# A change to a kernel

A Trainium2 kernel in raw Bass for eight cores. Each change is traced through the code before it is run; then its result is given, and at the end why.

## The inputs

From the reference program:

~~~python
D_MODEL = 1024
BATCH = 8
SEQ = 2048
DEPTH = 4
CHUNK = 64
Q_BLOCK = 128
EPS = 1e-6
NEG_INF = -1e30
FOX_HEADS = 8
FOX_HEAD_DIM = 64
FOX_WIDTH = FOX_HEADS * FOX_HEAD_DIM
CONV_WIDTH = D_MODEL - FOX_WIDTH
CONV_TAPS = 3
FOX_GATE_BIAS_MEAN = 2.0
AB_IN_COLS = 3 * FOX_WIDTH + FOX_HEADS + 3 * CONV_WIDTH
HGRN_HEADS = 8
HGRN_HEAD_DIM = D_MODEL // HGRN_HEADS
HGRN_WIDTH = HGRN_HEADS * HGRN_HEAD_DIM
C_IN_COLS = 4 * HGRN_WIDTH
FFN_HIDDEN = -(-8 * D_MODEL // (3 * 256)) * 256
N_AB_LAYERS = (DEPTH + 1) // 2
N_C_LAYERS = DEPTH // 2
kernel_name = "hybrid_fox_shortconv_hgrn2_trunk"
def setup_inputs(seed: int = 0) -> dict:
    key = jax.random.key(seed)
    ks = jax.random.split(key, 14)
    f32 = jnp.float32
    def w(k, shape, fan_in):
        return jax.random.normal(k, shape, f32) * (fan_in ** -0.5)
    def gain(k, shape):
        return 1.0 + 0.02 * jax.random.normal(k, shape, f32)
    return {
        "x": jax.random.normal(ks[0], (BATCH, SEQ, D_MODEL), f32),
        "norm_mix": gain(ks[1], (DEPTH, D_MODEL)),
        "norm_ffn": gain(ks[2], (DEPTH, D_MODEL)),
        "final_norm": gain(ks[3], (D_MODEL,)),
        "ab_w_in": w(ks[4], (N_AB_LAYERS, D_MODEL, AB_IN_COLS), D_MODEL),
        "fox_f_bias": FOX_GATE_BIAS_MEAN + 0.5 * jax.random.normal(ks[5], (N_AB_LAYERS, FOX_HEADS), f32),
        "conv_w": w(ks[6], (N_AB_LAYERS, CONV_TAPS, CONV_WIDTH), CONV_TAPS),
        "ab_w_out": w(ks[7], (N_AB_LAYERS, D_MODEL, D_MODEL), D_MODEL),
        "c_w_in": w(ks[8], (N_C_LAYERS, D_MODEL, C_IN_COLS), D_MODEL),
        "c_lower_bounds": 0.5 * jax.random.normal(ks[9], (N_C_LAYERS, HGRN_WIDTH), f32),
        "c_head_norm": gain(ks[10], (N_C_LAYERS, HGRN_WIDTH)),
        "c_w_out": w(ks[11], (N_C_LAYERS, HGRN_WIDTH, D_MODEL), HGRN_WIDTH),
        "ffn_w_in": w(ks[12], (DEPTH, D_MODEL, 2 * FFN_HIDDEN), D_MODEL),
        "ffn_w_out": w(ks[13], (DEPTH, FFN_HIDDEN, D_MODEL), FFN_HIDDEN),
    }
~~~

## The kernel

This version passes the check below. Parts that the changes do not touch are left out, as marked.

~~~python
import contextlib
import numpy as np
import concourse.bass as bass
import concourse.mybir as mybir
from concourse.bass_utils import run_bass_kernel_spmd
F32 = mybir.dt.float32
BF16 = mybir.dt.bfloat16
AF = mybir.ActivationFunctionType
ALU = mybir.AluOpType
S = 2048
D = 1024
NKC = 8
# ... lines 13 to 36 left out
K_ONES = 128
# ... lines 38 to 61 left out
        self.res = list(res)
class Tracker:
# ... lines 64 to 70 left out
    def _wait(self, eng, reads, writes):
# ... lines 72 to 77 left out
        for so, v in deps.items():
            if so is eng and eng.skip_self:
                continue
            if eng.waited.get(so, 0) >= v:
# ... lines 82 to 84 left out
    def op(self, eng, fn, reads=(), writes=()):
        if self.plan:
            return
        self._wait(eng, reads, writes)
        inst = fn()
        eng.cnt += 1
        inst.then_inc(eng.sem, 1)
        for r in reads:
            r.readers[eng] = eng.cnt
        for w in writes:
            w.writers[eng] = eng.cnt
    def dma(self, q, so, fn, reads=(), writes=()):
# ... lines 97 to 99 left out
        inst = fn()
# ... lines 101 to 106 left out
def flat_res(*items):
    out = []
    for it in items:
        if isinstance(it, Res):
            out.append(it)
        elif isinstance(it, Buf):
            out.extend(it.res)
        else:
            for x in it:
                out.extend(flat_res(x))
    return out
def build(layers, final, n_ab, n_c, n_ffn, comps=("mix", "ffn")):
    nc = bass.Bass("TRN2", target_bir_lowering=False)
    es = contextlib.ExitStack()
    T = Tracker()
# ... lines 122 to 140 left out
    with es:
        def sb(name, shape, dt):
            return es.enter_context(nc.sbuf_tensor(name, list(shape), dt))
# ... lines 144 to 150 left out
        hmid = sb("hmid", [128, 16], F32)
        gsc = sb("gsc", [128, 2, 3, 16], F32)
        ps = es.enter_context(nc.psum_tensor("ps", [128, 8, 512], F32))
        psf = ps[:, :, :].rearrange("p b c -> p (b c)")
        PE = Eng(nc, es, "pe", nc.tensor, skip_self=True)
        ACT = Eng(nc, es, "act", nc.scalar)
        DVE = Eng(nc, es, "dve", nc.vector)
# ... lines 158 to 173 left out
        bank = [Res(f"bank{i}") for i in range(8)]
        ring_res = [Res(f"ring{i}") for i in range(RING_BYTES // GRAN)]
        small_res = Res("small")
        deriv_res = Res("deriv")
        cst_res = Res("cst")
        hmid_res = Res("hmid")
# ... lines 180 to 192 left out
        onesb = cst[:, K_ONES:K_ONES + 128]
# ... lines 194 to 198 left out
        class WStream:
# ... lines 200 to 220 left out
            def _pump(self):
                while self.i_issue < len(self.plan):
                    key, src, a, b = self.plan[self.i_issue]
# ... lines 224 to 233 left out
                    dst = ring[:, off // 2:off // 2 + a * b]
                    res = ring_res[off // GRAN:(off + nb) // GRAN]
                    k = i % RING_SEMS
                    T.dma(POOL, ring_sems[k], lambda: nc.gpsimd.dma_start(out=dst, in_=src),
# ... lines 238 to 241 left out
            def get(self, key, src, a, b):
                if T.plan:
                    self.plan.append((key, src, a, b))
                    bf = Buf(ring[:, 0:a * b].rearrange("p (a b) -> p a b", a=a), [ring_res[0]])
                    bf.widx = -1
                    return bf
                i = self.i_get
                self.i_get += 1
                assert self.plan[i][0] == key, (self.plan[i][0], key)
                if i not in self.slots:
                    self._pump()
                return self.slots.pop(i)
# ... lines 254 to 263 left out
        def proj_fm(w, c0, m, banks):
            for kc in range(NKC):
                def fn():
                    inst = None
                    for tt in range(4):
                        inst = nc.tensor.matmul(ps[0:m, banks[tt], :], lhsT=w.ap[:, kc, c0:c0 + m],
                                                rhs=hT[:, kc, tt * 512:(tt + 1) * 512],
                                                start=(kc == 0), stop=(kc == NKC - 1))
                    return inst
                T.op(PE, fn, reads=flat_res(w, h_res[kc]), writes=[bank[b] for b in banks])
        def proj_tile(w, c0, m, b, t):
            def fn():
                inst = None
                for kc in range(NKC):
                    inst = nc.tensor.matmul(ps[0:m, b, :], lhsT=w.ap[:, kc, c0:c0 + m],
                                            rhs=hT[:, kc, t * 512:(t + 1) * 512],
                                            start=(kc == 0), stop=(kc == NKC - 1))
                return inst
            T.op(PE, fn, reads=flat_res(w, ht_res[t]), writes=[bank[b]])
        class Norm:
# ... lines 284 to 295 left out
            def ss(self, t, c):
# ... lines 297 to 304 left out
                if c == NKC - 1:
                    rs = self.rs[t % 2]
# ... lines 307 to 311 left out
            def apply(self, n=NKC):
                while self.todo and n:
                    n -= 1
                    t, c = self.todo.pop(0)
                    sl = slice(t * 512, (t + 1) * 512)
                    rs = self.rs[t % 2]
                    fin = self.gcol == C_GFIN
                    dst = xT if fin else hT
# ... lines 320 to 325 left out
            def store(self, t, c=0, n=NKC):
                sl = slice(t * 512, (t + 1) * 512)
# ... lines 328 to 330 left out
        class Ready:
            def __init__(self):
                self.left = []
            def need(self, t):
                while self.left and self.left[0][0] <= t:
                    self.left.pop(0)[1]()
            def hint(self):
                if len(self.left) == 1:
                    self.left.pop(0)[1]()
        def first_norm(gcol):
# ... lines 341 to 346 left out
            rd = Ready()
            rd.left = [(t, lambda t=t: tile(t)) for t in range(4)]
            return rd
        class OutProj:
# ... lines 351 to 355 left out
            def step(self, banks):
                t, dc = divmod(self.i, NKC)
                b = banks[self.nb % len(banks)]
                self.nb += 1
                w = self.w[dc // 2]
                cs = slice((dc % 2) * 128, (dc % 2) * 128 + 128)
                nk = self.nk
                parts = [(0, nk)] if dc else [(0, nk - 1), (nk - 1, nk)]
                for j0, j1 in parts:
                    rr = [self.rhs(j, t) for j in range(j0, j1)]
                    def fn():
                        inst = None
                        for j in range(j0, j1):
                            inst = nc.tensor.matmul(ps[:, b, :], lhsT=w.ap[:, j, cs], rhs=rr[j - j0].ap,
                                                    start=(j == 0), stop=(j == nk - 1))
                        return inst
                    T.op(PE, fn, reads=flat_res(w, rr), writes=[bank[b]])
                sl = slice(t * 512, (t + 1) * 512)
                T.op(DVE, lambda: nc.vector.tensor_tensor(out=xT[:, dc, sl], in0=xT[:, dc, sl], in1=ps[:, b, :], op=ALU.add),
                     reads=[bank[b], x_res[dc][t]], writes=[x_res[dc][t]])
                self.nm.square(t, dc)
                self.nm.apply(1)
                if self.i >= 2:
                    self.nm.ss(*divmod(self.i - 2, NKC))
                self.i += 1
            def run(self, banks):
                while self.i < 32:
                    self.step(banks)
                rd = Ready()
                def tail():
                    self.nm.apply()
                    self.nm.ss(3, 6)
                    self.nm.ss(3, 7)
                    self.nm.apply()
                rd.left = [(3, tail)]
                return rd
        def load_wout(units, src):
            out = []
            for dcp in range(4):
                bf = ubuf(units[dcp], 1, shape=("p (a b) -> p a b", dict(a=8)))
                dst = ubuf(units[dcp], 1)
                s_ = src(dcp)
                T.dma(POOL, sem_wo[dcp], lambda: nc.gpsimd.dma_start(out=dst.ap, in_=s_), writes=dst.res)
                out.append(bf)
            return out
        def ffn(gl, fi, rd, gnext):
# ... lines 402 to 405 left out
            for hc in range(NHC):
# ... lines 407 to 437 left out
                if hc == n0 - 1:
                    for dcp in range(4):
                        wo = W.get(("ffn_out", gl, dcp), ffn_out_d[fi, dcp][:, 0:n0 * 256], n0, 256)
                        for dcl in range(2):
                            dc = dcp * 2 + dcl
                            b0 = 4 * dcl
                            for j in range(n0):
                                a = ubuf(j, 1)
                                def fn():
                                    inst = None
                                    for tt in range(4):
                                        inst = nc.tensor.matmul(ps[:, b0 + tt, :], lhsT=wo.ap[:, j, dcl * 128:(dcl + 1) * 128],
                                                                rhs=a.ap[:, tt * 512:(tt + 1) * 512],
                                                                start=(j == 0), stop=(j == n0 - 1))
                                    return inst
# ... lines 453 to 459 left out
        def fox_layer(gl, ai, rd, gnext):
# ... lines 461 to 480 left out
            T.op(ACT, lambda: nc.scalar.activation(out=v4(F0.ap), in_=ps[0:8, 0:4, :], func=AF.Exp,
                                                   scale=-1.0, bias=nfb),
# ... lines 483 to 493 left out
            T.op(DVE, lambda: nc.vector.tensor_tensor(out=F1.ap, in0=F0.ap, in1=chl.ap[:, 1, :], op=ALU.subtract),
# ... lines 495 to 502 left out
            for j in range(4):
# ... lines 504 to 508 left out
                else:
                    wcx = W.get(("ab_conv_cx", gl, j), ab_cx_d[ai, j], NKC, 256)
# ... lines 511 to 515 left out
                T.op(DVE, lambda: nc.vector.tensor_tensor(out=v4(Zb.ap[:, 2:S + 2]), in0=v4(T0.ap),
                                                          in1=ps[:, b0:b0 + 4, :], op=ALU.mult),
                     reads=flat_res(T0, bank[b0:b0 + 4]), writes=Zb.res)
                wb = W.get(("ab_conv_b", gl, j), ab_cb_d[ai, j], NKC, 128)
# ... lines 520 to 522 left out
                T.op(DVE, lambda: nc.vector.tensor_scalar(out=Yb.ap, in0=Zb.ap[:, 0:S], scalar1=cw(0), scalar2=None,
                                                          op0=ALU.mult),
                     reads=flat_res(Zb, small_res), writes=Yb.res)
                T.op(DVE, lambda: nc.vector.scalar_tensor_tensor(out=Yb.ap, in0=Zb.ap[:, 1:S + 1], scalar=cw(1),
                                                                 in1=Yb.ap, op0=ALU.mult, op1=ALU.add),
                     reads=flat_res(Zb, Yb, small_res), writes=Yb.res)
                T.op(DVE, lambda: nc.vector.scalar_tensor_tensor(out=Yb.ap, in0=Zb.ap[:, 2:S + 2], scalar=cw(2),
                                                                 in1=Yb.ap, op0=ALU.mult, op1=ALU.add),
                     reads=flat_res(Zb, Yb, small_res), writes=Yb.res)
                T.op(DVE, lambda: nc.vector.tensor_tensor(out=v4(bout[j].ap), in0=v4(Yb.ap), in1=ps[:, a0:a0 + 4, :],
                                                          op=ALU.mult),
# ... lines 534 to 544 left out
            def pair_fillers(g):
                s2 = (g % 2) * 2
                watt = W.get(("ab_att", gl, g), ab_att_d[ai, g], NKC, 384)
                fl = []
                for which, c0, dst in ((0, 0, qaug), (1, 128, kaug)):
                    for half in range(2):
                        for kc in range(NKC):
                            def fn(kc=kc, half=half, c0=c0):
                                def mm():
                                    inst = None
                                    for t2 in range(2):
                                        tt = half * 2 + t2
                                        inst = nc.tensor.matmul(ps[:, 5 + t2, :], lhsT=watt.ap[:, kc, c0:c0 + 128],
                                                                rhs=hT[:, kc, tt * 512:(tt + 1) * 512],
                                                                start=(kc == 0), stop=(kc == NKC - 1))
                                    return inst
                                T.op(PE, mm, reads=flat_res(watt, h_res[kc]), writes=bank[5:7])
                            fl.append(fn)
                        for hh in range(2):
                            def fe(hh=hh, half=half, which=which, dst=dst):
                                o = dst[s2 + hh].ap[0:64, half * 1024:(half + 1) * 1024].rearrange("p (a b) -> p a b", a=2)
                                i_ = ps[hh * 64:hh * 64 + 64, 5:7, :]
                                if which == 0:
                                    T.op(DVE, lambda: nc.vector.tensor_scalar(out=o, in0=i_, scalar1=0.125, scalar2=None,
                                                                              op0=ALU.mult),
                                         reads=bank[5:7], writes=dst[s2 + hh].res)
                                else:
                                    T.op(DVE, lambda: nc.vector.tensor_copy(out=o, in_=i_),
                                         reads=bank[5:7], writes=dst[s2 + hh].res)
                            fl.append(fe)
                for qd in range(4):
                    for t4 in range(4):
                        def fv(qd=qd, t4=t4):
# ... lines 578 to 586 left out
                            T.op(PE, mm, reads=flat_res(watt, h_res), writes=[bank[7]])
                        fl.append(fv)
                    for hh in range(2):
# ... lines 590 to 594 left out
                        fl.append(fve)
                for hh in range(2):
# ... lines 597 to 604 left out
                    fl.append(fr)
                fl.append(lambda: W.release(watt))
                return fl
            steps = []
            for qt in range(4):
                for j in range(4 * qt + 4):
                    r = j - 4 * qt
                    steps.append((qt, j, 128 * r if r > 0 else 0, r >= 0))
            for f in pair_fillers(0):
                f()
            for g in range(4):
# ... lines 616 to 618 left out
                for hh in range(2):
# ... lines 620 to 622 left out
                    def emit_s(si):
                        qt, j, off, diag = steps[si]
                        sbk = sbanks[si % 3]
                        def fn():
                            inst = nc.tensor.matmul(ps[:, sbk, off:512], lhsT=kaug[i].ap[0:70, j * 128:(j + 1) * 128],
                                                    rhs=qaug[i].ap[0:70, qt * 512 + off:(qt + 1) * 512],
                                                    start=True, stop=(not diag))
                            if diag:
                                inst = nc.tensor.matmul(ps[:, sbk, off:off + 128], lhsT=ident, rhs=maskneg,
                                                        start=False, stop=True)
                            return inst
                        T.op(PE, fn, reads=flat_res(kaug[i], qaug[i], cst_res), writes=[bank[sbk]])
                    def emit_norm(qt):
                        ob = 3 + qt % 2
                        T.op(ACT, lambda: nc.scalar.activation(out=rb.ap, in_=ps[64:128, ob, :], func=AF.Ln),
                             reads=[bank[ob]], writes=rb.res)
                        T.op(ACT, lambda: nc.scalar.activation(out=rb.ap, in_=rb.ap, func=AF.Exp, scale=-1.0),
                             reads=rb.res, writes=rb.res)
                        T.op(DVE, lambda: nc.vector.tensor_tensor(
                            out=aout[h // 2].ap[(h % 2) * 64:(h % 2) * 64 + 64, qt * 512:(qt + 1) * 512],
                            in0=ps[0:64, ob, :], in1=rb.ap, op=ALU.mult),
                            reads=flat_res(bank[ob], rb), writes=aout[h // 2].res)
                    emit_s(0)
                    emit_s(1)
                    for si, (qt, j, off, diag) in enumerate(steps):
# ... lines 648 to 651 left out
                        ob = 3 + qt % 2
                        T.op(ACT, lambda: nc.scalar.activation(out=pt.ap[:, off:512], in_=ps[:, sbk, off:512],
                                                               func=AF.Exp),
# ... lines 655 to 657 left out
                        T.op(PE, lambda: nc.tensor.matmul(ps[:, ob, off:512], lhsT=vaug[i].ap[:, j, :],
                                                          rhs=pt.ap[:, off:512], start=(j == 0), stop=(j == 4 * qt + 3)),
                             reads=flat_res(pt, vaug[i]), writes=[bank[ob]])
# ... lines 661 to 663 left out
                        if j == 4 * qt + 3:
                            deferred.append((2, qt))
                    for _, q in deferred:
                        emit_norm(q)
                for f in fillers:
                    f()
            rhs = lambda j, t: abuf((17 + j if j < 4 else 9 + j) * 4096 + t * 1024, 1024)
            op = OutProj(wout, 8, rhs, gnext, [6, 7], 8)
            return op.run([0, 1, 2, 3, 4, 5])
        def hgrn_layer(gl, ci, rd, gnext):
# ... lines 674 to 689 stand in the diff
            Wb = [abuf(W0 + i * 512, 512, F32) for i in range(4)]
            SB = [abuf(SB0 + i * 256, 256) for i in range(8)]
            b7bf = psf[:, 7 * 512:7 * 512 + 256].bitcast(BF16)
            pend = []
            nbank = [0]
            def pump(fl):
                if fl:
                    mm, evac = fl.pop(0)
                    b = nbank[0] % 3
                    nbank[0] += 1
                    mm(b)
                    pend.append((evac, b))
                    if len(pend) > 1:
                        e, eb = pend.pop(0)
                        e(eb)
            def flush():
                while pend:
                    e, eb = pend.pop(0)
                    e(eb)
            def proj_items(key, src, h, evac):
                w = W.get((key, gl, h), src, NKC, 128)
                fl = []
                for q in range(4):
                    def mm(b, q=q):
                        def fn():
                            inst = None
                            for kc in range(NKC):
                                inst = nc.tensor.matmul(ps[:, b, :], lhsT=w.ap[:, kc, :],
                                                        rhs=hT[:, kc, q * 512:(q + 1) * 512],
                                                        start=(kc == 0), stop=(kc == NKC - 1))
                            return inst
                        T.op(PE, fn, reads=flat_res(w, h_res), writes=[bank[b]])
                        if q == 3:
                            W.release(w)
                    fl.append((mm, lambda b, q=q: evac(b, q)))
                return fl
            def f_items(h):
                def evac(b, q):
                    dst = quarter(AB0, q, 1, F32)
                    T.op(ACT, lambda: nc.scalar.activation(out=dst.ap, in_=ps[:, b, :], func=AF.Sigmoid),
                         reads=[bank[b]], writes=dst.res)
                return proj_items("c_f", c_f_d[ci, h], h, evac)
            def g_items(h):
                def evac(b, q):
                    dst = G(h, q)
                    T.op(ACT, lambda: nc.scalar.activation(out=dst.ap, in_=ps[:, b, :], func=AF.Silu),
                         reads=[bank[b]], writes=dst.res)
                return proj_items("c_g", c_g_d[ci, h], h, evac)
            def q_items(h):
                noml = deriv[:, DV_NOML + gj * 8 + h:DV_NOML + gj * 8 + h + 1]
                def evac(b, q):
                    dst = QT(h, q)
                    e = quarter(BB0, q, 1, F32)
                    T.op(DVE, lambda: nc.vector.scalar_tensor_tensor(out=dst.ap, in0=ps[:, b, :], scalar=noml,
                                                                     in1=e.ap, op0=ALU.mult, op1=ALU.mult),
                         reads=flat_res(bank[b], e, deriv_res), writes=dst.res)
                return proj_items("c_q", c_q_d[ci, h], h, evac)
            def v_items(pair, part, parts):
                n = 8 // parts
                w = W.get(("c_v", gl, pair, part), c_v_d[ci, pair], NKC, 256)
                fl = []
                for i in range(n):
                    t2 = part * n + i
                    def mm(b, t2=t2, i=i):
                        def fn():
                            inst = None
                            for k in range(2):
                                o = ps[:, b, :].rearrange("p (a k e) -> p a k e", a=2, k=2)[:, :, k, :]
                                tt = 2 * t2 + k
                                for kc in range(NKC):
                                    inst = nc.tensor.matmul(o, lhsT=hT[:, kc, tt * 128:(tt + 1) * 128],
                                                            rhs=w.ap[:, kc, :].rearrange("p (a e) -> p a e", a=2),
                                                            start=(kc == 0), stop=(kc == NKC - 1))
                            return inst
                        T.op(PE, fn, reads=flat_res(w, h_res), writes=[bank[b]])
                        if i == n - 1:
                            W.release(w)
                    def evac(b, t2=t2):
                        o = Uf[:, 2 * pair * 2048:(2 * pair + 2) * 2048].rearrange("p (a x) -> p a x", a=2)[
                            :, :, t2 * 256:(t2 + 1) * 256]
                        res = [r for a in range(2) for r in abuf((2 * pair + a) * 4096 + t2 * 512, 512).res]
                        T.op(ACT, lambda: nc.scalar.copy(out=o, in_=ps[:, b, :].rearrange("p (a x) -> p a x", a=2)),
# ... lines 772 to 782 stand in the diff
                init = 0.0 if half == 0 else CB.ap[:, 1023:1024]
# ... lines 784 to 811 stand in the diff
                                                                 op0=ALU.add, op1=ALU.mult),
# ... lines 813 to 819 stand in the diff
                    in1=gsc[:, h % 2, 0, 4 * q:4 * q + n].rearrange("p (c o) -> p c o", o=1).broadcast_to([128, n, 128]),
# ... lines 821 to 827 stand in the diff
                    for i in range(n):
                        inst = nc.tensor.transpose(b7bf[:, i * 128:(i + 1) * 128], ke.ap[:, i * 128:(i + 1) * 128], ident)
                    return inst
                T.op(PE, fnt, reads=flat_res(ke, cst_res), writes=[bank[7]])
                def fna():
                    inst = None
                    for i in range(4):
                        c0 = i * 128
                        nc.tensor.matmul(ps[0:64, 5, c0:c0 + 128], lhsT=kt.ap[:, c0:c0 + 64],
                                         rhs=qt.ap[:, c0:c0 + 128], start=True, stop=True)
                        inst = nc.tensor.matmul(ps[64:128, 5, c0 + 64:c0 + 128], lhsT=kt.ap[:, c0 + 64:c0 + 128],
# ... lines 839 to 845 stand in the diff
                T.op(DVE, lambda: nc.vector.tensor_tensor(
                    out=v4(dm.ap), in0=v4(ps[:, 5, :]),
# ... lines 848 to 854 stand in the diff
                    for i in range(n):
                        inst = nc.tensor.matmul(ps[:, 6, i * 128:(i + 1) * 128], lhsT=kd.ap[:, i * 128:(i + 1) * 128],
                                                rhs=v.ap[:, i * 128:(i + 1) * 128], start=True, stop=True)
                    return inst
                T.op(PE, fn, reads=flat_res(kd, v), writes=[bank[6]])
                for i in range(n):
                    c = 4 * q + i
                    u = ps[:, 6, i * 128:(i + 1) * 128]
                    sn, sp = Wb[c % 4], Wb[(c - 1) % 4]
                    gr = gsc_res[h % 2]
                    if c == 0:
                        T.op(DVE, lambda: nc.vector.tensor_copy(out=sn.ap, in_=u), reads=[bank[6]], writes=sn.res)
                    else:
                        b12 = gsc[:, h % 2, 2, c - 1:c]
                        T.op(DVE, lambda: nc.vector.scalar_tensor_tensor(out=sn.ap, in0=sp.ap, scalar=b12, in1=u,
                                                                         op0=ALU.mult, op1=ALU.add),
                             reads=flat_res(sp, gr, bank[6]), writes=sn.res)
                    b1 = gsc[:, h % 2, 1, c:c + 1]
                    sbn = SB[(c + 1) % 8]
                    T.op(ACT, lambda: nc.scalar.activation(out=sbn.ap, in_=sn.ap, func=AF.Copy, scale=b1),
# ... lines 875 to 1027 stand in the diff
            T.dma(SP, sem_misc, lambda: nc.sync.dma_start(out=small[:, :], in_=small_d[:, :]), writes=[small_res])
            T.dma(POOL, sem_cst, lambda: nc.gpsimd.dma_start(out=cst[:, :], in_=const_d[:, :]), writes=[cst_res])
            for t in range(4):
                for k in range(2):
                    T.dma(SP, sem_xc[2 * t + k], lambda: nc.sync.dma_start(
                        out=xT[:, 4 * k:4 * k + 4, t * 512:(t + 1) * 512],
                        in_=xT_d[k * 512:(k + 1) * 512, t * 512:(t + 1) * 512].rearrange("(a p) s -> p a s", p=128)),
                        writes=[x_res[c][t] for c in range(4 * k, 4 * k + 4)])
            T.op(DVE, lambda: nc.vector.memset(deriv[:, :], 0.0), writes=[deriv_res])
            T.op(DVE, lambda: nc.vector.memset(deriv[:, NDERIV - 1:NDERIV], EPS), writes=[deriv_res])
            T.op(DVE, lambda: nc.vector.memset(deriv[:, NDERIV - 2:NDERIV - 1], 1.0), writes=[deriv_res])
            T.op(DVE, lambda: nc.vector.tensor_tensor(out=deriv[:, DV_LB + 8:DV_LB + 16], in0=small[:, C_CLB + 8:C_CLB + 16],
                                                      in1=small[:, C_CLB:C_CLB + 8], op=ALU.subtract),
                 reads=[small_res, deriv_res], writes=[deriv_res])
            T.op(ACT, lambda: nc.scalar.activation(out=deriv[:, DV_LB + 8:DV_LB + 16], in_=deriv[:, DV_LB + 8:DV_LB + 16],
                                                   func=AF.Sigmoid),
                 reads=[deriv_res], writes=[deriv_res])
            T.op(DVE, lambda: nc.vector.tensor_scalar(out=deriv[:, DV_OML:DV_OML + 16], in0=deriv[:, DV_LB:DV_LB + 16],
                                                      scalar1=-1.0, scalar2=1.0, op0=ALU.mult, op1=ALU.add),
                 reads=[deriv_res], writes=[deriv_res])
            T.op(DVE, lambda: nc.vector.tensor_scalar(out=deriv[:, DV_NOML:DV_NOML + 16], in0=deriv[:, DV_LB:DV_LB + 16],
                                                      scalar1=1.0, scalar2=-1.0, op0=ALU.mult, op1=ALU.add),
                 reads=[deriv_res], writes=[deriv_res])
            T.op(DVE, lambda: nc.vector.tensor_scalar(out=deriv[:, DV_NFB:DV_NFB + 2], in0=small[:, C_FBIAS:C_FBIAS + 2],
                                                      scalar1=-1.0, scalar2=None, op0=ALU.mult),
                 reads=[small_res, deriv_res], writes=[deriv_res])
        def body():
            stages = []
            for (gl, mi, fi) in layers:
                if "mix" in comps:
                    stages.append((hgrn_layer if gl % 2 else fox_layer, gl, mi, C_GMIX + gl * 8))
                if "ffn" in comps:
                    stages.append((ffn, gl, fi, C_GFFN + gl * 8))
            gnext = [s[3] for s in stages[1:]] + [C_GFIN if final else None]
            rd = first_norm(stages[0][3])
            for (fn, gl, i, _), gn in zip(stages, gnext):
                rd = fn(gl, i, rd, gn)
            rd.need(3)
            if not T.plan:
                nc.sync.wait_ge(sem_out.sem, sem_out.cnt)
        T.plan = True
        body()
        T.plan = False
# ... lines 1071 to 1074 left out
def _consts():
# ... lines 1076 to 1083 left out
    c[:, K_SCAN:K_SCAN + 1024] = np.broadcast_to((tt % 128) != 64, (128, 1024))
# ... lines 1085 to 1122 left out
def run_layers(xT_list, inp, wts, layer_ids, final, comps=("mix", "ffn")):
# ... lines 1124 to 1128 left out
    for i, l in enumerate(layer_ids):
        if l % 2 == 0:
            layers.append((l, ia, i)); ia += 1
        else:
            layers.append((l, ic, i)); ic += 1
# ... lines 1134 to 1148 left out
    res = run_bass_kernel_spmd(nc, in_maps, core_ids=list(range(NCORES)))
# ... lines 1150 to 1157 left out
~~~

## The check

Each version is built for the chip and then run in the instruction-level simulator with its race detector on. The run must end, and the outputs must be finite and agree with the reference within bounds. A version can fail by a data race, a semaphore race, a deadlock, NaN or inf, wrong values, a read of memory that it has not written, or a refusal by the build. The simulator fills memory that was never written with NaN and refuses most reads of bytes that still belong to an earlier tile.

## Change 1, to the kernel above

~~~diff
--- before.py
+++ after.py
@@ -674,16 +674,16 @@
             gj = gl // 2
             KB = 1024
             VO0, AB0, BB0, CB0 = 0, 32 * KB, 40 * KB, 48 * KB
-            QT0, KT0, G0 = 56 * KB, 62 * KB, 66 * KB
-            KD0, DM0, W0, SB0 = 72 * KB, 74 * KB, 76 * KB, 78 * KB
-            O20, RS0, KE0 = 80 * KB, 82 * KB, 86 * KB
+            QT0, KT0, G0 = 56 * KB, 61 * KB, 65 * KB
+            KD0, O20, DM0, W0, SB0 = 72 * KB, 73 * KB, 74 * KB, 76 * KB, 78 * KB
+            RS0, OG0, KE0 = 80 * KB, 82 * KB, 86 * KB
             def quarter(base, q, n=1, dt=BF16):
                 sz = 1024 if dt == BF16 else 2048
                 return abuf(base + q * sz, n * sz, dt)
             AB, BB, CB = [abuf(o, 8 * KB, F32) for o in (AB0, BB0, CB0)]
             CB3 = CB.ap.rearrange("p (c t) -> p c t", t=128)
-            QT = lambda h, q: quarter(QT0, (4 * h + q) % 6)
-            G = lambda h, q: quarter(G0, (4 * h + q) % 6)
+            QT = lambda h, q: quarter(QT0, (4 * h + q) % 5)
+            G = lambda h, q: quarter(G0, (4 * h + q) % 7)
             KT = lambda q: quarter(KT0, q)
             VO = lambda h, q: quarter(VO0 + h * 4096, q)
             OT = [ubuf(h, 1) for h in range(8)]
@@ -772,11 +772,12 @@
                              reads=[bank[b]], writes=res)
                     fl.append((mm, evac))
                 return fl
-            def prep_ln(h):
+            def prep_ln(h, half):
                 lb = deriv[:, DV_LB + gj * 8 + h:DV_LB + gj * 8 + h + 1]
                 oml = deriv[:, DV_OML + gj * 8 + h:DV_OML + gj * 8 + h + 1]
-                T.op(ACT, lambda: nc.scalar.activation(out=BB.ap, in_=AB.ap, func=AF.Ln, scale=oml, bias=lb),
-                     reads=flat_res(AB, deriv_res), writes=BB.res)
+                src, dst = quarter(AB0, 2 * half, 2, F32), quarter(BB0, 2 * half, 2, F32)
+                T.op(ACT, lambda: nc.scalar.activation(out=dst.ap, in_=src.ap, func=AF.Ln, scale=oml, bias=lb),
+                     reads=flat_res(src, deriv_res), writes=dst.res)
             def prep_scan(half):
                 src = quarter(BB0, 2 * half, 2, F32)
                 dst = quarter(CB0, 2 * half, 2, F32)
@@ -784,28 +785,33 @@
                 T.op(DVE, lambda: nc.vector.tensor_tensor_scan(out=dst.ap, data0=scanmask, data1=src.ap, initial=init,
                                                                op0=ALU.mult, op1=ALU.add),
                      reads=flat_res(src, cst_res, [] if half == 0 else quarter(CB0, 1, 1, F32)), writes=dst.res)
-            def prep_mid(h):
+            def prep_mid(h, half):
                 hx = gsc[:, h % 2, :, :]
-                T.op(DVE, lambda: nc.vector.tensor_copy(out=hmid[:, :], in_=CB3[:, :, 63]), reads=CB.res,
+                cb = quarter(CB0, 2 * half, 2, F32)
+                cs = slice(8 * half, 8 * half + 8)
+                T.op(DVE, lambda: nc.vector.tensor_copy(out=hmid[:, cs], in_=CB3[:, cs, 63]), reads=cb.res,
                      writes=[hmid_res])
-                T.op(DVE, lambda: nc.vector.tensor_copy(out=hx[:, 0, :], in_=CB3[:, :, 127]), reads=CB.res,
+                T.op(DVE, lambda: nc.vector.tensor_copy(out=hx[:, 0, cs], in_=CB3[:, cs, 127]), reads=cb.res,
                      writes=[gsc_res[h % 2]])
+                T.op(DVE, lambda: nc.vector.tensor_tensor(
+                    out=CB3[:, cs, 0:64], in0=CB3[:, cs, 0:64],
+                    in1=hmid[:, cs].rearrange("p (c o) -> p c o", o=1).broadcast_to([128, 8, 64]), op=ALU.subtract),
+                    reads=flat_res(cb, hmid_res), writes=cb.res)
+            def prep_gsc(h):
+                hx = gsc[:, h % 2, :, :]
                 T.op(DVE, lambda: nc.vector.tensor_tensor(out=hx[:, 1, 0:15], in0=hmid[:, 1:16], in1=hx[:, 0, 0:15],
                                                           op=ALU.subtract),
                      reads=[hmid_res, gsc_res[h % 2]], writes=[gsc_res[h % 2]])
-                T.op(DVE, lambda: nc.vector.tensor_tensor(
-                    out=CB3[:, :, 0:64], in0=CB3[:, :, 0:64],
-                    in1=hmid[:, :].rearrange("p (c o) -> p c o", o=1).broadcast_to([128, 16, 64]), op=ALU.subtract),
-                    reads=flat_res(CB, hmid_res), writes=CB.res)
                 T.op(DVE, lambda: nc.vector.tensor_tensor(out=hx[:, 2, 0:15], in0=hx[:, 0, 1:16], in1=hx[:, 1, 0:15],
                                                           op=ALU.add),
                      reads=[gsc_res[h % 2]], writes=[gsc_res[h % 2]])
                 T.op(ACT, lambda: nc.scalar.activation(out=hx[:, :, 0:15], in_=hx[:, :, 0:15], func=AF.Exp),
                      reads=[gsc_res[h % 2]], writes=[gsc_res[h % 2]])
-            def prep_exp():
-                T.op(ACT, lambda: nc.scalar.activation(out=BB.ap, in_=CB.ap, func=AF.Exp), reads=CB.res, writes=BB.res)
-                T.op(ACT, lambda: nc.scalar.activation(out=CB.ap, in_=CB.ap, func=AF.Exp, scale=-1.0),
-                     reads=CB.res, writes=CB.res)
+            def prep_exp(half):
+                src, dst = quarter(CB0, 2 * half, 2, F32), quarter(BB0, 2 * half, 2, F32)
+                T.op(ACT, lambda: nc.scalar.activation(out=dst.ap, in_=src.ap, func=AF.Exp), reads=src.res, writes=dst.res)
+                T.op(ACT, lambda: nc.scalar.activation(out=src.ap, in_=src.ap, func=AF.Exp, scale=-1.0),
+                     reads=src.res, writes=src.res)
             def prep_k(q):
                 a, e, dst = quarter(AB0, q, 1, F32), quarter(CB0, q, 1, F32), KT(q)
                 T.op(DVE, lambda: nc.vector.scalar_tensor_tensor(out=dst.ap, in0=a.ap, scalar=-1.0, in1=e.ap,
@@ -813,7 +819,7 @@
                      reads=flat_res(a, e), writes=dst.res)
             def b_ke(h, q):
                 n = 4 if q < 3 else 3
-                kt, ke = KT(q), quarter(KE0, q % 2)
+                kt, ke = KT(q), quarter(KE0, 0)
                 T.op(DVE, lambda: nc.vector.tensor_tensor(
                     out=ke.ap[:, 0:n * 128].rearrange("p (a c) -> p a c", a=n),
                     in0=kt.ap[:, 0:n * 128].rearrange("p (a c) -> p a c", a=n),
@@ -821,7 +827,7 @@
                     op=ALU.mult),
                     reads=flat_res(kt, gsc_res[h % 2]), writes=ke.res)
             def b_ta(h, q):
-                kt, qt, ke = KT(q), QT(h, q), quarter(KE0, q % 2)
+                kt, qt, ke = KT(q), QT(h, q), quarter(KE0, 0)
                 n = 4 if q < 3 else 3
                 def fnt():
                     inst = None
@@ -839,7 +845,7 @@
                                                 rhs=qt.ap[:, c0 + 64:c0 + 128], start=True, stop=True)
                     return inst
                 T.op(PE, fna, reads=flat_res(kt, qt), writes=[bank[5]])
-                kd = quarter(KD0, q % 2)
+                kd = quarter(KD0, 0)
                 dm = quarter(DM0, q % 2)
                 T.op(DVE, lambda: nc.vector.tensor_copy(out=kd.ap[:, 0:n * 128], in_=b7bf[:, 0:n * 128]),
                      reads=[bank[7]], writes=kd.res)
@@ -848,7 +854,7 @@
                     in1=cmask.rearrange("p (o c) -> p o c", o=1).broadcast_to([128, 4, 128]), op=ALU.mult),
                     reads=flat_res(bank[5], cst_res), writes=dm.res)
             def b_u(h, q):
-                kd, v = quarter(KD0, q % 2), VO(h, q)
+                kd, v = quarter(KD0, 0), VO(h, q)
                 n = 4 if q < 3 else 3
                 def fn():
                     inst = None
@@ -875,153 +881,107 @@
                          reads=flat_res(sn, gr), writes=sbn.res)
             def b_pvi(h, q):
                 dm, v, qt = quarter(DM0, q % 2), VO(h, q), QT(h, q)
-                ob = 3 + q % 2
                 for i in range(4):
                     c = 4 * q + i
                     sl = slice(i * 128, (i + 1) * 128)
                     def fn():
-                        inst = nc.tensor.matmul(ps[:, ob, sl], lhsT=v.ap[:, sl], rhs=dm.ap[:, sl],
+                        inst = nc.tensor.matmul(ps[:, 3, sl], lhsT=v.ap[:, sl], rhs=dm.ap[:, sl],
                                                 start=True, stop=(c == 0))
                         if c > 0:
-                            inst = nc.tensor.matmul(ps[:, ob, sl], lhsT=SB[c % 8].ap, rhs=qt.ap[:, sl],
+                            inst = nc.tensor.matmul(ps[:, 3, sl], lhsT=SB[c % 8].ap, rhs=qt.ap[:, sl],
                                                     start=False, stop=True)
                         return inst
-                    T.op(PE, fn, reads=flat_res(dm, v, qt, SB[c % 8] if c > 0 else []), writes=[bank[ob]])
-                o2 = quarter(O20, q % 2)
-                T.op(ACT, lambda: nc.scalar.activation(out=o2.ap, in_=ps[:, ob, :], func=AF.Square),
-                     reads=[bank[ob]], writes=o2.res)
+                    T.op(PE, fn, reads=flat_res(dm, v, qt, SB[c % 8] if c > 0 else []), writes=[bank[3]])
+                o2, og, g = quarter(O20, 0), quarter(OG0, q % 2, 1, F32), G(h, q)
+                T.op(ACT, lambda: nc.scalar.activation(out=o2.ap, in_=ps[:, 3, :], func=AF.Square),
+                     reads=[bank[3]], writes=o2.res)
+                T.op(DVE, lambda: nc.vector.tensor_tensor(out=og.ap, in0=ps[:, 3, :], in1=g.ap, op=ALU.mult),
+                     reads=flat_res(bank[3], g, o2), writes=og.res)
             def b_ss(h, q):
-                o2 = quarter(O20, q % 2)
-                T.op(PE, lambda: nc.tensor.matmul(ps[:, 7, :], lhsT=onesb, rhs=o2.ap, start=True, stop=True),
-                     reads=flat_res(o2, cst_res), writes=[bank[7]])
+                o2 = quarter(O20, 0)
+                T.op(PE, lambda: nc.tensor.matmul(ps[:, 4, :], lhsT=onesb, rhs=o2.ap, start=True, stop=True),
+                     reads=flat_res(o2, cst_res), writes=[bank[4]])
             def b_norm(h, q):
                 hn = small[:, C_HNORM + gj * 8 + h:C_HNORM + gj * 8 + h + 1]
-                rs, g, ot = quarter(RS0, q % 2, 1, F32), G(h, q), VO(h, q)
-                tb = rs
-                ob = 3 + q % 2
-                T.op(ACT, lambda: nc.scalar.activation(out=rs.ap, in_=ps[:, 7, :], func=AF.Ln, scale=1.0 / 128,
+                rs, og, ot = quarter(RS0, 0, 1, F32), quarter(OG0, q % 2, 1, F32), VO(h, q)
+                T.op(ACT, lambda: nc.scalar.activation(out=rs.ap, in_=ps[:, 4, :], func=AF.Ln, scale=1.0 / 128,
                                                        bias=eps_ap),
-                     reads=flat_res(bank[7], deriv_res), writes=rs.res)
+                     reads=flat_res(bank[4], deriv_res), writes=rs.res)
                 T.op(ACT, lambda: nc.scalar.activation(out=rs.ap, in_=rs.ap, func=AF.Exp, scale=-0.5),
                      reads=rs.res, writes=rs.res)
-                T.op(DVE, lambda: nc.vector.scalar_tensor_tensor(out=tb.ap, in0=ps[:, ob, :], scalar=hn, in1=rs.ap,
+                T.op(DVE, lambda: nc.vector.scalar_tensor_tensor(out=ot.ap, in0=og.ap, scalar=hn, in1=rs.ap,
                                                                  op0=ALU.mult, op1=ALU.mult),
-                     reads=flat_res(bank[ob], rs, small_res), writes=tb.res)
-                T.op(DVE, lambda: nc.vector.tensor_tensor(out=ot.ap, in0=tb.ap, in1=g.ap, op=ALU.mult),
-                     reads=flat_res(tb, g), writes=ot.res)
-            def fill(fl):
+                     reads=flat_res(og, rs, small_res), writes=ot.res)
+            T.op(DVE, lambda: nc.vector.memset(ps[64:128, 5, :], 0.0), writes=[bank[5]])
+            at = {}
+            def put(P, fn, *args):
+                at.setdefault(P, []).append((fn, args))
+            for n in range(8):
+                P0 = 16 * n
+                d = 4 if n == 0 else 0
+                if n > 1:
+                    put(P0 + 8, b_norm, n - 2, 3)
+                put(P0 + 8 - d, prep_ln, n, 0)
+                put(P0 + 8 - d, prep_ln, n, 1)
+                put(P0 + 9 - d, prep_scan, 0)
+                put(P0 + 10 - d, prep_scan, 1)
+                put(P0 + 10 - d, prep_mid, n, 0)
+                put(P0 + 11 - d, prep_exp, 0)
+                put(P0 + 12 - d, prep_mid, n, 1)
+                put(P0 + 12 - d, prep_exp, 1)
+                put(P0 + 13 - d, prep_gsc, n)
+                for q in range(4):
+                    put(P0 + 13 + q, prep_k, q)
+            for n in range(8):
+                P0 = 16 * n
+                for q in range(4):
+                    put(P0 + 16 + 4 * q, b_ke, n, q)
+                    put(P0 + 17 + 4 * q, b_ta, n, q)
+                    put(P0 + 19 + 4 * q, b_u, n, q)
+                    put(P0 + 22 + 4 * q, b_pvi, n, q)
+                    late = 1 if q == 0 and n > 0 else 0
+                    put(P0 + 24 + 4 * q + late, b_ss, n, q)
+                    if q < 3 or n > 5:
+                        put(P0 + 24 + 4 * q + late, b_norm, n, q)
+            def slot(P, fl):
                 if fl:
                     pump(fl)
-                elif op is not None:
-                    op.step([0, 1])
+                for fn, args in at.get(P, []):
+                    fn(*args)
+            f, g, v = f_items(0), g_items(0), v_items(0, 0, 1)
+            for k, fl in enumerate((f, f, f, g, g, g, f, g)):
+                if k < 3:
+                    rd.need(k)
+                if k == 6:
+                    rd.need(3)
+                slot(k - 4, fl)
+                if k == 0:
+                    rd.hint()
+            for k in range(8):
+                slot(4 + k, v)
+            fl = q_items(0)
+            for k in range(4):
+                slot(12 + k, fl)
+            for n in range(1, 8):
+                for k, src in enumerate((f_items, g_items, None, q_items)):
+                    if src is not None:
+                        fl = src(n)
+                    elif n < 7:
+                        fl = v_items((n + 1) // 2, (n + 1) % 2, 2)
+                    else:
+                        fl = []
+                    for i in range(4):
+                        slot(16 * n + 4 * k + i, fl)
+            flush()
             op = None
-            T.op(DVE, lambda: nc.vector.memset(ps[64:128, 5, :], 0.0), writes=[bank[5]])
-            fl = f_items(0)
-            fv = v_items(0, 0, 1)
-            rd.need(0)
-            pump(fl)
-            rd.hint()
-            rd.need(1)
-            pump(fl)
-            rd.need(2)
-            pump(fl)
-            for _ in range(4):
-                pump(fv)
-            rd.need(3)
-            pump(fl)
-            pump(fv)
-            prep_ln(0)
-            prep_scan(0)
-            prep_scan(1)
-            prep_mid(0)
-            for _ in range(3):
-                pump(fv)
-            prep_exp()
-            fl = q_items(0) + g_items(0)
-            for i in range(8):
-                pump(fl)
-                if i < 4:
-                    prep_k(i)
-            for h in range(8):
-                nxt = h + 1 if h < 7 else None
-                fl = f_items(nxt) if nxt else []
-                if not nxt:
+            for P in range(128, 149):
+                if P == 129:
                     op = OutProj(load_wout([8, 9, 10, 11], lambda dcp: c_out_d[ci, dcp]), 8,
                                  lambda j, t: VO(j, t), gnext, [2], 12)
-                if h > 0:
-                    b_pvi(h - 1, 3)
-                b_ke(h, 0)
-                b_ta(h, 0)
-                b_ke(h, 1)
-                pump(fl)
-                pump(fl)
-                b_u(h, 0)
-                pump(fl)
-                pump(fl)
-                b_pvi(h, 0)
-                if h < 6:
-                    fl = v_items(1 + h // 2, h % 2, 2)
-                if h > 0:
-                    b_ss(h - 1, 3)
-                pump(fl)
-                if h == 6 or h == 7:
-                    flush()
-                if nxt:
-                    prep_ln(nxt)
-                    prep_scan(0)
-                if h > 0:
-                    b_norm(h - 1, 3)
-                b_ta(h, 1)
-                b_ke(h, 2)
-                b_ss(h, 0)
-                pump(fl)
-                b_norm(h, 0)
-                b_u(h, 1)
-                if nxt:
-                    prep_scan(1)
-                fill(fl)
-                if nxt:
-                    prep_mid(nxt)
-                fill(fl)
-                if nxt:
-                    flush()
-                    prep_exp()
-                    fl = q_items(nxt)
-                b_pvi(h, 1)
-                fill(fl)
-                b_ta(h, 2)
-                b_ke(h, 3)
-                b_ss(h, 1)
-                fill(fl)
-                b_u(h, 2)
-                if nxt:
-                    prep_k(0)
-                b_norm(h, 1)
-                fill(fl)
-                if nxt:
-                    prep_k(1)
-                fill(fl)
-                b_pvi(h, 2)
-                if nxt:
-                    fl = g_items(nxt)
-                b_ta(h, 3)
-                if nxt:
-                    prep_k(2)
-                b_ss(h, 2)
-                b_norm(h, 2)
-                fill(fl)
-                b_u(h, 3)
-                if nxt:
-                    prep_k(3)
-                fill(fl)
-                fill(fl)
-                fill(fl)
-                if not nxt:
-                    b_pvi(h, 3)
-                    b_ss(h, 3)
-                    b_norm(h, 3)
-            flush()
-            return op.run([0, 1, 3, 4, 5, 6])
+                if P > 137:
+                    op.step([0, 1])
+                slot(P, [])
+            return op.run([0, 1, 5, 6, 7])
         eps_ap = deriv[:, NDERIV - 1:NDERIV]
         one_ap = deriv[:, NDERIV - 2:NDERIV - 1]
         def setup():
~~~

### Trace

1. The diff, hunk by hunk.
   - Layout: QT0 56K, KT0 61K, G0 65K, KD0 72K, O20 73K, RS0 80K, new OG0 82K. QT goes mod 6 to mod 5, G mod 6 to mod 7.
   - `prep_ln`, `prep_mid` and `prep_exp` work by half; `prep_gsc` is split out.
   - KE0, KD0 and O20 become single buffers.
   - `b_pvi` uses bank 3 only and writes `og`; `b_ss` and `b_norm` use bank 4.
   - A table `at` of slots -4..148 replaces the hand schedule. `op.step([0, 1])` runs for P > 137, then `run([0, 1, 5, 6, 7])`.

2. Layout in KiB. QT takes 56-61, KT 61-65, G 65-72, KD 72-73, O2 73-74, DM 74-76. Wb is 4×512 B at 76-78, SB 8×256 B at 78-80, RS one f32 quarter at 80-82, OG two f32 quarters at 82-86, KE 86-87. Nothing overlaps, and the end is below the old 88.

3. The Tracker orders every pair of accesses that shares a Res, in program order. The danger is therefore a ring slot overwritten before its last reader is emitted, or a read emitted before its write. `slot` pumps first and then runs `at[P]`. The evac of an item runs at the next pump, because `len(pend) > 1` is needed. Apart from the delayed `b_norm(n - 2, 3)`, prep entries were put first, so within one slot they precede the b entries.

4. AB, BB and CB. `f_items(n)` is pumped at 16n+q, so AB quarter q lands at 16n+1+q. `prep_ln(n)` is at 16n+8, and `prep_k(n,q)`, the last AB reader, at 16n+13+q. `prep_k(n,3)` is at 16n+16 and the next AB write at 16n+17. For n = 0 the order f,f,f,g,g,g,f,g at slots -4..3 evacuates f3 at slot 3, and `prep_ln` is at 4. BB is rewritten by exp at 16n+11 and 16n+12, read by the q evacs at 16n+13..16, and overwritten by the next `prep_ln` at 16n+24. These close.

5. Does splitting by half break the scan carry? Half 1 starts from `CB.ap[:, 1023:1024]`. At slot 16n+10 the table holds `prep_scan(1)` and then `prep_mid(n,0)`; the latter changes only columns 0:64 of chunks 0-7, and the exponentiation of half 0 is at 16n+11. The carry is read raw, and the read list names quarter 1, which holds element 1023. `prep_mid(n,1)` precedes `prep_exp(1)` in slot 12. The shapes are [128,8,64] against hmid [128,8] broadcast.

6. `prep_gsc` at 16n+13 needs hmid columns 1 to 15 and hx row 0. Both halves were written at 10 and 12. The old code subtracted from CB between these steps, which does not touch hmid or row 0, so the values stay equal. The Exp reads rows 0..2, columns 0:15, all written. The last gsc reader is `b_u(n,3)` at 16n+31; parity reuse by n+2 starts at 16n+42. For n = 0, d = 4 shifts it to 9, before `b_ke(0,0)` at 16.

7. QT mod 5, with m = 4n+q. The write is at 16n+13+q, and the reads at 4m+17 and 4m+22. Item m+5 is written, relative to 16n, at 30, 31, 32, 45 for q = 0..3; the last reads are at 22, 26, 30, 34. The tightest margin is two slots. For n = 7 the last evac is in `flush()` before slot 128, and its first reader is at 141.

8. G mod 7. `b_pvi(m)` reads it at 4m+22. Item m+7 is written, relative to 16n, at 24, 37, 38, 39 against reads at 22, 26, 30, 34. First trip: G(1,3) lands on G(0,0) at slot 24, after slot 22. In the empty slots 120..123 the pending g3 of head 7 waits until 124; its reader is at 146, and the former owner (6,0) was read at 118.

9. Single buffers. KE is written at 4m+16, read at 4m+17, rewritten at 4m+20. KD: 4m+17, 4m+19, 4m+21. O2: 4m+22, 4m+24 (25 when late), 4m+26. DM: 4m+17, 4m+22, with the same parity back at 4m+25. KT(n,q) is rewritten at 16n+13+q, after `b_ta(n-1,q)` at 16n+1+4q. SB: `b_u(m)` at 4m+19, `b_pvi(m)` at 4m+22, `b_u(m+1)` at 4m+23. Each read precedes the overwrite.

10. Can bank 4 lose a sum before its delayed norm? For n ≤ 5, `b_ss(n,3)` is at 16n+36 and `b_norm(n,3)` at 16(n+2)+8 = 16n+40. The next bank 4 write is `b_ss(n+1,0)`, with `late` = 1, at 16n+41. OG of that item is read at 4m+28 and rewritten at 4m+30. For n = 6 and 7 the norm shares the slot of its ss and follows it. All 32 norms appear once.

11. Bank 3: ScalarE Square and the VectorE multiply both read it, and the Trainium skill's PSUM page says that even two reads from two engines in one bank collide. The multiply lists `o2` among its reads, which Square writes, so it waits for Square. The next `b_pvi` matmul writes bank 3 and so waits for both. The multiply has one PSUM input, legal on VectorE. `b_norm` then forms o·g·hn·rs, the same product reordered.

12. V: pair 0 is pumped at slots 4..11, and `b_u(0,0)` is at 19. Pair 1 finishes by 44, head 2 needs it at 51; pair 2 by 76 against 83; pair 3 by 108 against 115. `b_norm` overwrites VO only after `b_u` and `b_pvi` of that quarter.

13. The tail. `load_wout` at P = 129 takes units 8-11, bytes 32K-48K, which are AB and BB; their last readers are at 128 and in the flush. `op.step` starts at 138, after `b_norm(7,0)` at 137. Steps 8..10 (t = 1) run at 146..148, after `b_norm(7,1)` at 140. The last norm, (7,3), is at 148, inside `range(128, 149)`, and `run` follows. The Norm scratch lines for unit 12 are left out; the old code also stepped while QT at 56K and 57K was live.

14. The start. `rd.need(0..2)` precede f0..f2, `need(3)` precedes f3 and g3, and `hint` comes after the first pump as before. G at 65K-68K is now written before `need(3)`; where a remaining norm tail keeps scratch is on lines left out, though a lone tail has run at the hint. Weight gets run in the same order in the plan pass, since the schedule does not depend on it; the ring size is not printed, but the three held tiles total 8 KiB per partition.

15. Closures: `T.op` calls `fn` at once, and `put` stores its arguments, so late binding does not bite. No printed line fails. The riskiest new access is the delayed `b_norm(n,3)` on bank 4, at 16n+40 before `b_ss(n+1,0)` at 16n+41; next is the QT ring with its two-slot margin. The forecast is a pass.

Verdict before the run: it passes the check (chance of passing: 90 in 100).

### Result

The version passed the check. It also gave the right result on a Trainium2 chip.

## Why change 1 passed

A near version failed with a data race:

~~~text
PsumBankConflict: PSUM bank conflict (core 0): Activation READ(ps) and the earlier DVE READ(ps) both use PSUM bank 3, partitions 0-31, and nothing orders them: the earlier instruction is DVE instruction #366 and engine Activation is only synchronized with DVE instructions through #363.
Prior Instruction I-8004 : DVE TensorTensor out=[dt.float32@U_set+20992:[[22528, 128], [1, 512]]] in=[dt.float32@ps_set+1536:[[4096, 128], [1, 512]], dt.bfloat16@U_set+33792:[[45056, 128], [1, 512]]] op=AluOpType.mult  update:S[s_dve]++1
[cut]
~~~

From that version to this one:

~~~diff
--- before.py
+++ after.py
@@ -675,5 +675,5 @@
             KB = 1024
             VO0, AB0, BB0, CB0 = 0, 32 * KB, 40 * KB, 48 * KB
-            QT0, KT0, G0 = 56 * KB, 62 * KB, 66 * KB
+            QT0, KT0, G0 = 56 * KB, 61 * KB, 65 * KB
             KD0, O20, DM0, W0, SB0 = 72 * KB, 73 * KB, 74 * KB, 76 * KB, 78 * KB
             RS0, OG0, KE0 = 80 * KB, 82 * KB, 86 * KB
@@ -683,6 +683,6 @@
             AB, BB, CB = [abuf(o, 8 * KB, F32) for o in (AB0, BB0, CB0)]
             CB3 = CB.ap.rearrange("p (c t) -> p c t", t=128)
-            QT = lambda h, q: quarter(QT0, (4 * h + q) % 6)
-            G = lambda h, q: quarter(G0, (4 * h + q) % 6)
+            QT = lambda h, q: quarter(QT0, (4 * h + q) % 5)
+            G = lambda h, q: quarter(G0, (4 * h + q) % 7)
             KT = lambda q: quarter(KT0, q)
             VO = lambda h, q: quarter(VO0 + h * 4096, q)
@@ -897,5 +897,5 @@
                      reads=[bank[3]], writes=o2.res)
                 T.op(DVE, lambda: nc.vector.tensor_tensor(out=og.ap, in0=ps[:, 3, :], in1=g.ap, op=ALU.mult),
-                     reads=flat_res(bank[3], g), writes=og.res)
+                     reads=flat_res(bank[3], g, o2), writes=og.res)
             def b_ss(h, q):
                 o2 = quarter(O20, 0)
@@ -979,5 +979,5 @@
                     op = OutProj(load_wout([8, 9, 10, 11], lambda dcp: c_out_d[ci, dcp]), 8,
                                  lambda j, t: VO(j, t), gnext, [2], 12)
-                if P > 136:
+                if P > 137:
                     op.step([0, 1])
                 slot(P, [])
~~~

The easiest place to break is bank 3 in `b_pvi`. After the last matmul of a quarter, ScalarE reads the bank for `o2` (`func=AF.Square`) and VectorE reads it for `og`. `T.op` records both as readers of `bank[3]`. Two reads create no dependency on each other, so on account of the bank each would wait only for the matmul.

One of the changed lines closes this: `reads=flat_res(bank[3], g, o2)`. Square lists `writes=o2.res`, so VectorE must wait for Square's semaphore although the multiply uses no byte of `o2`. The next `b_pvi` matmul writes `bank[3]` and so follows both readers.

The near version had `reads=flat_res(bank[3], g)`. Its message names an Activation READ and DVE #366, a multiply that reads `ps_set+1536`, the start of bank 3, and writes `U_set+20992`. Times 4 bytes that is 83968, or `OG0` at 82 KiB, so #366 is this line. The Activation instruction is cut from the message; it is likely the Square of the same quarter.

The deciding rule is in the message and in the Trainium skill's PSUM page, which agree: two engines may not use one bank and quadrant at once, reads against reads included. The chip run of this version gave the right result; no chip run of the near version is shown.

The trace in hindsight. The forecast was right. Step 11 decided it: "so it waits for Square" names the dependency whose absence produced the message. Step 14 is false in "G at 65K-68K is now written before `need(3)`". An evac runs at the next pump, so only g0 and g1 are out by k = 5, and g2 follows at k = 6, after `rd.need(3)`. The range is 65K-67K. Step 3 is false in "orders every pair of accesses that shares a Res": two reads of one Res are not ordered, as the near version's message shows, so an overwritten slot or an early read was not the only danger; step 11 made up for it on bank 3. Step 14's scratch placement and step 13's unit 12 lines rested on left-out code; the pass settles both for the checked inputs.

To carry over. When a change makes a second engine read a PSUM bank, check that something orders the two reads. A tracker that records no dependency between two readers needs an added one where nothing else orders them, here the first reader's output in the second's read list.
